# A change to a kernel

A Trainium2 kernel in raw Bass. Each change is traced through the code before it is run; then its result is given, and at the end why.

## The inputs

From the reference program:

~~~python
D_MODEL = 1024
BATCH = 1
SEQ = 512
DEPTH = 2
GRID_W = 64
CTX_LEN = 256
Q_BLOCK = 128
ROPE_BASE = 10000.0
LN_EPS = 1e-6
RMS_EPS = 1e-6
SUBLN_EPS = 1e-5
DA_HEADS = D_MODEL // 256
DA_DIM = 64
DA_VDIM = 2 * DA_DIM
MLA_HEADS = D_MODEL // 256
MLA_Q_RANK = D_MODEL // 4
MLA_KV_RANK = D_MODEL // 8
MLA_NOPE = 64
MLA_ROPE = 32
MLA_VDIM = 64
NA_HEADS = D_MODEL // 256
NA_DIM = 64
NA_KH = 8
NA_KW = 16
D_FF = 4 * D_MODEL
MIX_WIDTH = DA_HEADS * DA_VDIM + MLA_HEADS * MLA_VDIM + NA_HEADS * NA_DIM
IN_SIZES = (DA_HEADS * 2 * DA_DIM, DA_HEADS * 2 * DA_DIM, DA_HEADS * DA_VDIM,
            MLA_Q_RANK, MLA_KV_RANK, MLA_ROPE,
            NA_HEADS * NA_DIM, NA_HEADS * NA_DIM, NA_HEADS * NA_DIM)
IN_WIDTH = sum(IN_SIZES)
DN_ALPHA = (2.0 * DEPTH) ** 0.25
DN_BETA = (8.0 * DEPTH) ** -0.25
kernel_name = 'hybrid_parallel_head_dit_block'
_drawn_inputs = setup_inputs
def setup_inputs(seed: int = 0) -> dict:
    key = jax.random.key(seed)
    ks = jax.random.split(key, 24)
    def nrm(k, shape, s):
        return jax.random.normal(k, shape, jnp.float32) * s
    nl = DEPTH
    return {
        'x': nrm(ks[0], (BATCH, SEQ, D_MODEL), 1.0),
        'c': nrm(ks[1], (BATCH, D_MODEL), 1.0),
        'ctx': nrm(ks[2], (BATCH, CTX_LEN, D_MODEL), 1.0),
        'c_ctx': nrm(ks[3], (D_MODEL,), 1.0),
        'w_mod': nrm(ks[4], (nl, D_MODEL, 6 * D_MODEL), 0.5 * D_MODEL ** -0.5),
        'b_mod': nrm(ks[5], (nl, 6 * D_MODEL), 0.01),
        'w_in': nrm(ks[6], (nl, D_MODEL, IN_WIDTH), D_MODEL ** -0.5),
        'da_lam_q1': nrm(ks[7], (nl, DA_DIM), 0.1),
        'da_lam_k1': nrm(ks[8], (nl, DA_DIM), 0.1),
        'da_lam_q2': nrm(ks[9], (nl, DA_DIM), 0.1),
        'da_lam_k2': nrm(ks[10], (nl, DA_DIM), 0.1),
        'da_subln_g': 1.0 + nrm(ks[11], (nl, DA_VDIM), 0.01),
        'mla_q_norm_g': 1.0 + nrm(ks[12], (nl, MLA_Q_RANK), 0.01),
        'mla_w_uq': nrm(ks[13], (nl, MLA_Q_RANK, MLA_HEADS * (MLA_NOPE + MLA_ROPE)), MLA_Q_RANK ** -0.5),
        'mla_kv_norm_g': 1.0 + nrm(ks[14], (nl, MLA_KV_RANK), 0.01),
        'mla_w_ukv': nrm(ks[15], (nl, MLA_KV_RANK, MLA_HEADS * (MLA_NOPE + MLA_VDIM)), MLA_KV_RANK ** -0.5),
        'na_rpb': nrm(ks[16], (nl, NA_HEADS, 2 * NA_KH - 1, 2 * NA_KW - 1), 0.05),
        'w_out': nrm(ks[17], (nl, MIX_WIDTH, D_MODEL), DN_BETA * MIX_WIDTH ** -0.5),
        'ln1_g': 1.0 + nrm(ks[18], (nl, D_MODEL), 0.01),
        'ln1_b': nrm(ks[19], (nl, D_MODEL), 0.01),
        'w_ff1': nrm(ks[20], (nl, D_MODEL, D_FF), D_MODEL ** -0.5),
        'w_ff2': nrm(ks[21], (nl, D_FF, D_MODEL), DN_BETA * D_FF ** -0.5),
        'ln2_g': 1.0 + nrm(ks[22], (nl, D_MODEL), 0.01),
        'ln2_b': nrm(ks[23], (nl, D_MODEL), 0.01),
    }
def setup_inputs(seed=0):
    import zlib
    import numpy as np
    out = dict(_drawn_inputs(seed))
    spreads = {}
    factors = {'ctx': 3.088,
     'b_mod': 6.405,
     'da_lam_q1': 8.0,
     'da_lam_k1': 8.0,
     'da_lam_q2': 8.0,
     'da_lam_k2': 8.0,
     'da_subln_g': 8.0,
     'mla_q_norm_g': 8.0,
     'mla_w_uq': 7.913,
     'mla_kv_norm_g': 8.0,
     'mla_w_ukv': 3.166,
     'na_rpb': 64.0,
     'ln1_g': 4.079,
     'ln1_b': 4.091,
     'ln2_g': 3.907,
     'ln2_b': 4.03}
    for name, (base, spread) in spreads.items():
        noise = np.random.default_rng([zlib.crc32(name.encode()), seed]).standard_normal(out[name].shape)
        drawn = base * np.exp(spread * noise) if base else spread * noise
        out[name] = __import__('jax').numpy.asarray(drawn.astype(out[name].dtype))
    for name, factor in factors.items():
        out[name] = (out[name] * factor).astype(out[name].dtype)
    return out
~~~

## The kernel

This version passes the check below. Parts that the changes do not touch are left out, as marked.

~~~python
from contextlib import ExitStack
import numpy as np
import concourse.bass as bass
from concourse import mybir
P = 128
F32 = mybir.dt.float32
F32R = mybir.dt.float32r
ALU = mybir.AluOpType
ACT = mybir.ActivationFunctionType
AX = mybir.AxisListType
D = 1024
DEPTH = 2
GRID_W = 64
SEQ = 512
CTX = 256
ROWS = SEQ // GRID_W
TOK = SEQ + CTX
LT = SEQ // P
NT = TOK // P
KT = D // P
HEADS = 4
HD = 64
DA_V = 2 * HD
ROPE = 32
MQ = HD + ROPE
Q_RANK, KV_RANK = D // 4, D // 8
# ... lines 27 to 32 left out
ALPHA = (2.0 * DEPTH) ** 0.25
LN_EPS = 1e-6
RMS_EPS = 1e-6
# ... lines 36 to 38 left out
UW = 256
# ... lines 40 to 49 left out
WMOD_UNITS = 6 * D // UW
MR = 3
WM_FIRST = 2 * D // UW
V_BMOD, V_G1, V_B1, V_G2, V_B2, V_QN, V_KN, V_C, V_CC, V_ROWS = 0, 48, 56, 64, 72, 80, 82, 83, 91, 99
SHIFT1, SCALE1, GATE1, SHIFT2, SCALE2, GATE2 = (8 * i for i in range(6))
SKEW = 64 * 129
def shape_constants():
# ... lines 57 to 59 left out
    row, col = (tok // GRID_W).astype(np.float32), (tok % GRID_W).astype(np.float32)
# ... lines 61 to 77 left out
    c64, s64, r64 = tables(HD, P)
    c32, s32, r32 = tables(ROPE, MQ)
    q = np.arange(P) % GRID_W
    start = np.clip(q - NA_KW // 2, 0, GRID_W - NA_KW)
# ... lines 82 to 88 stand in the diff
    with ctx:
        def sb(name, shape, dt=F32):
            return ctx.enter_context(nc.sbuf_tensor(name, shape, dt))
        def sem(name):
            return ctx.enter_context(nc.semaphore(name))
        xt_hi = sb("xt_hi", [P, KT, TOK], F32R)
# ... lines 95 to 100 left out
        arena = sb("arena", [P, 20480])
        rot64, rot32 = sb("rot64", [P, P]), sb("rot32", [MQ, MQ])
        ident = sb("ident", [P, P])
        mod_rows = sb("mod_rows", [96, P])
        mask = sb("mask", [P, GRID_W])
        vec = [sb(f"vec{l}", [P, V_ROWS]) for l in range(DEPTH)]
# ... lines 107 to 113 stand in the diff
        subln = [sb(f"subln{l}", [P, DA_V]) for l in range(DEPTH)]
        att_st = sb("att_st", [P, 6, 12])
        ln_st = sb("ln_st", [P, NT, 17])
        rms_st = sb("rms_st", [P, 2 * NT])
        rms_eps = sb("rms_eps", [P, 2 * NT])
        rms_inv = sb("rms_inv", [P, 2 * NT])
        neg_half = sb("neg_half", [P, 2 * NT])
        def ar(c, *dims, parts=P):
            n = int(np.prod(dims))
            v = arena[0:parts, c:c + n]
            if len(dims) == 2:
                v = v.rearrange("p (a b) -> p a b", b=dims[1])
            if len(dims) == 3:
                v = v.rearrange("p (a b c) -> p a b c", b=dims[1], c=dims[2])
            return v
# ... lines 129 to 135 stand in the diff
        da_p, da_pt, da_y = ar(9216, 2, 2, TOK), ar(12288, 2, TOK), ar(13824, 2, 512)
        da_o, da_junk = ar(14848, 2, 128), ar(15104, 128)
        ml_q, ml_k, ml_v = ar(0, HEADS, TOK, parts=MQ), ar(3072, HEADS, TOK, parts=MQ), ar(6144, NT, 256)
        ml_rows = ar(15232, NT, Q_RANK + KV_RANK + ROPE)
        ml_cq, ml_ckv, ml_kr = ar(7680, 2, TOK), ar(9216, TOK), ar(9984, TOK)
# ... lines 141 to 153 left out
        psum = ctx.enter_context(nc.psum_tensor("psum", [P, 8 * 512], F32))
        def bank(b, n=512, parts=P, at=0):
            return psum[0:parts, b * 512 + at:b * 512 + at + n]
        y_dram = nc.dram_tensor("y_scratch", [NT, P, HEADS * DA_V], F32).ap()
        x_dram = nc.dram_tensor("x_scratch", [NT, P, D], F32).ap()
        mod_dram = nc.dram_tensor("mod_scratch", [DEPTH, 2, 6 * D], F32).ap()
        skew_dram = nc.dram_tensor("skew_scratch", [DEPTH, HEADS * 15, SKEW], F32).ap()
        pe_phase, act_phase, dve_phase, pool_phase = (sem(n) for n in ("pe_phase", "act_phase", "dve_phase", "pool_phase"))
        raw_landed = [sem("raw_landed0"), sem("raw_landed1")]
        w_hi_ready, w_lo_ready = sem("w_hi_ready"), sem("w_lo_ready")
# ... lines 164 to 170 stand in the diff
        vec_turned, silu_exp, silu_ready, vec_ready = sem("vec_turned"), sem("silu_exp"), sem("silu_ready"), sem("vec_ready")
        modv_ready, mod_rows_landed, mod_turned = sem("modv_ready"), sem("mod_rows_landed"), sem("mod_turned")
# ... lines 173 to 180 left out
            def at(self, n):
                return self.sem, self.base + n
# ... lines 183 to 206 left out
        VU = D // UW
        def wmod_bank(n):
            return 7 if n >= WMOD_UNITS else 6 + n % 2
# ... lines 210 to 213 left out
        IN, ML, AT, YT, OP, LN, FF, BIAS = [], [], [], [], [], [], [], []
# ... lines 215 to 253 left out
        def _(sp):
            def load(u, dst, src):
                if not isinstance(u, int) or u >= 2:
                    sp.wait_ge(w_lo_ready, u - 1)
                return sp.dma_start(dst, src)
            def projection(l, u):
# ... lines 260 to 263 left out
                else:
                    c, n = (u - N_IN) * UW, UW
                    src = A["w_out"][l, :, c:c + n]
                load(g, w_view(w_raw, g, n), src.rearrange("(k p) n -> p k n", p=P)).then_inc(raw_landed[g % 2], 16)
            def b_row(v):
                l, m = v // 6, v % 6
                if v >= 2:
                    sp.wait_ge(mod_stored, 16 * (v - 1))
                if v in (2, 3):
                    sp.wait_ge(first_turned, 1)
                sp.dma_start(mod_row[l][v % 2], A["b_mod"][l, m * D:(m + 1) * D].partition_broadcast(2)).then_inc(b_landed[v % 2], 16)
            def store_row(v):
                l, m = v // 6, v % 6
                sp.wait_ge(row_added, VU * (v + 1))
                if v:
                    sp.wait_ge(mod_stored, 16 * v)
                sp.dma_start(mod_dram[l][:, m * D:(m + 1) * D], mod_row[l][v % 2]).then_inc(mod_stored, 16)
            def wmod(n):
                l, m = n // WMOD_UNITS, n % WMOD_UNITS
                if n % VU == 0 and m >= 2 * VU:
                    b_row(n // VU)
                if n % VU == VU - 1 and m >= 2 * VU - 1 and n != WM_FIRST + VU - 1:
                    store_row(n // VU - 1)
                if n >= MR:
                    sp.wait_ge(wm_used, n - MR + 1)
# ... lines 289 to 294 stand in the diff
                wmod(n)
            b_row(1)
            projection(0, 0)
            for n in range(MR, WM_FIRST):
# ... lines 299 to 312 left out
            for l in range(DEPTH):
# ... lines 314 to 327 left out
                with sp.Fori(0, GROUPS) as i:
                    for k in range(FU):
                        s = (u0 + k) % 2
                        if k < 2:
                            src = A["w_ff1"][l, :, bass.ds(i * GF + k * UW, UW)].rearrange("(k p) n -> p k n", p=P)
                            dst = w_view(w_raw, s)
                        else:
                            src = A["w_ff2"][l, bass.ds(i * GF, GF), (k - 2) * 512:(k - 1) * 512].rearrange("(k p) n -> p k n", p=P)
                            dst = w_view_ff2(w_raw, s)
                        load(i * FU + (u0 + k), dst, src).then_inc(raw_landed[s], 16)
        @block.gpsimd
        def _(pool):
            def end():
# ... lines 341 to 350 stand in the diff
                pool.dma_start(subln[l][:, :], A["da_subln_g"][l].partition_broadcast(P)).then_inc(lamv_landed, 16)
                pool.dma_start(pad[0:HEADS * 15, l, 48:79], A["na_rpb"][l].rearrange("h y x -> (h y) x")).then_inc(pad_landed, 16)
            def skew_tables():
                pool.wait_ge(pad_landed, 16 * DEPTH)
                for l in range(DEPTH):
                    dst = skew_dram[l].rearrange("r (q x) -> r q x", x=129)[:, :, 0:P]
                    src = pad[0:HEADS * 15, l, :].unsqueeze(1).broadcast_to([HEADS * 15, GRID_W, P])
                    pool.dma_start(dst, src).then_inc(skew_written, 16)
                pool.wait_ge(skew_written, 16 * DEPTH)
            def load_mod_rows(i):
                l, first, last = MOD_COLUMNS[i]
                pool.wait_ge(mod_stored, 16 * (6 * l + last // KT))
# ... lines 363 to 367 left out
            def store_y(l):
                s = AT[l][0]
                for qt in range(T_Q[l]):
                    for n in range(HEADS * qt, HEADS * (qt + 1)):
                        st = att_st[:, n % 6, :]
                        pool.wait_ge(*s["mean_square"].at(n + 1))
# ... lines 374 to 379 stand in the diff
                pool.dma_start(gain_row[:, 0, :], A["ln1_g" if w == 0 else "ln2_g"][l].partition_broadcast(P)).then_inc(s["gain_landed"].sem, 16)
                pool.dma_start(gain_row[:, 1, :], A["ln1_b" if w == 0 else "ln2_b"][l].partition_broadcast(P)).then_inc(s["gain_landed"].sem, 16)
            def gate_rows(s, l, w):
                gate = GATE1 if w == 0 else GATE2
                for strm in range(2 if T_Q[l] == NT else 1):
                    pool.dma_start(gate_row[:, strm, :],
                                   mod_dram[l, strm, gate * P:gate * P + D].partition_broadcast(P)).then_inc(s["gate_landed"].sem, 16)
            def residual(s, t, src):
                pool.tensor_tensor(x_res[:, t, :], src[:, t, :], gain_row[:, 0, :], ALU.mult).then_inc(s["res_gained"].sem, 1)
                pool.wait_ge(*s["res_gained"].at(t + 1))
                pool.tensor_tensor(x_res[:, t, :], x_res[:, t, :], gain_row[:, 1, :], ALU.add).then_inc(s["res_ready"].sem, 1)
            def spreads(s, l):
                for t in range(T_Q[l]):
# ... lines 393 to 396 left out
                    pool.tensor_tensor(st[:, 16:17], st[:, 12:13], st[:, 15:16], ALU.mult).then_inc(s["stats"].sem, 1)
            for l in range(DEPTH):
                fence(pool, l, "inA")
                pool.dma_start(cos64, A["k_cos64"]).then_inc(IN[l][0]["tables"].sem, 16)
                pool.dma_start(sin64, A["k_sin64"]).then_inc(IN[l][0]["tables"].sem, 16)
# ... lines 402 to 410 left out
                pool.dma_start(ml_wq[:, :, :], A["mla_w_uq"][l].rearrange("(k p) n -> p k n", p=P)).then_inc(ML[l]["weights"].sem, 16)
# ... lines 412 to 419 stand in the diff
                    for h in range(HEADS):
                        r = h * 15 + 1 - rr
                        src = skew_dram[l, r:r + 14, 63:63 + GRID_W * P].rearrange("j (q k) -> q j k", k=P)[:, :, 0:GRID_W]
                        dst = na_bias[rr * GRID_W:(rr + 1) * GRID_W, h, :].rearrange("p (j k) -> p j k", k=GRID_W)
                        pool.dma_start(dst, src).then_inc(BIAS[l]["landed"].sem, 16)
                pool.wait_ge(*BIAS[l]["landed"].at(16 * 2 * HEADS))
                b3 = na_bias[:, :, :].rearrange("p h (j k) -> p (h j) k", k=GRID_W)
                pool.tensor_tensor(b3, b3, mask[:, :].unsqueeze(1).broadcast_to([P, HEADS * 14, GRID_W]), ALU.add).then_inc(BIAS[l]["ready"].sem, 1)
                end()
                fence(pool, l, "atC")
                for t in range(T_Q[l]):
                    if t:
                        pool.wait_ge(*YT[l]["turned"].at(t))
                    pool.dma_start(y_in, y_dram[t]).then_inc(YT[l]["loaded"].sem, 16)
                end()
                fence(pool, l, "out")
                s = LN[l][0]
                gate_rows(s, l, 0)
                if l:
                    gain_rows(s, l - 1, 1)
                for t in range(T_Q[l]):
                    src = x_dram[t] if l else A["x"][0, t * P:(t + 1) * P, :] if t < LT else A["ctx"][0, (t - LT) * P:(t - LT + 1) * P, :]
# ... lines 442 to 463 left out
                for t in range(T_Q[l]):
# ... lines 465 to 467 left out
                    else:
                        pool.wait_ge(*s["out_gained"].at(t + 1))
                        pool.tensor_tensor(acc[:, t, :], acc[:, t, :], gain_row[:, 1, :], ALU.add).then_inc(s["out_ready"].sem, 1)
# ... lines 471 to 475 left out
        def _(act):
            def end():
                act.drain().then_inc(act_phase, 1)
            def split(u):
                if isinstance(u, int) and u >= DEPTH * N_UNITS:
                    return
                split_at(u % 2, u // 2)
# ... lines 483 to 488 stand in the diff
                if t >= 2:
# ... lines 490 to 496 left out
                act.activation(xt_hi[:, :, t * P:(t + 1) * P], h[:, t % 2, :].rearrange("p (k n) -> p k n", n=P), ACT.Copy).then_inc(s["hi"].sem, 1)
            act.wait_ge(vrow_landed[0], 16 * 9)
            for t in range(NT):
                src = A["x"][0, t * P:(t + 1) * P, :] if t < LT else A["ctx"][0, (t - LT) * P:(t - LT + 1) * P, :]
# ... lines 501 to 508 stand in the diff
            for l in range(DEPTH):
# ... lines 510 to 512 left out
            def in_tile(s, i, psum_bank, parts, raw, dst, scale, ctx_too):
# ... lines 514 to 518 left out
                act.activation(raw[0:parts, i % 2, :], bank(psum_bank, SEQ, parts), ACT.Copy, scale=scale).then_inc(s["raw"].sem, 1)
            def beside(l, g, parts, n):
                s = IN[l][g] if parts else None
                for h in halves_beside(parts, len(ITEMS[l]), n):
# ... lines 523 to 526 left out
                    if kind == "features":
                        c, w = parts[h // 2][3:]
                        dst, sc = (na_q, HD ** -0.5) if u == 8 else (na_k, 1.0)
                        act.activation(dst[:, i, c:c + w], bank(7, w), ACT.Copy, scale=sc).then_inc(s["part_copied"].sem, 1)
                    else:
                        w = IN_UNITS[u][1]
                        dst = ml_rows[:, i, 0:w] if u == 6 else ml_rows[:, i, Q_RANK:Q_RANK + w] if u == 7 else na_v[:, i, :]
# ... lines 534 to 536 left out
            def attention(l, g, nmaps, p, pt, parts, y_hi=None):
# ... lines 538 to 551 left out
                                           accum_out=st[:, 3:4]).then_inc(s["probs"].sem, 1)
                        else:
                            act.activation(p[:, n % 2, m, 0:nk], bank(b, nk), ACT.Exp, bias=st[:, m:m + 1],
                                           accum_out=st[:, 2 + m:3 + m]).then_inc(s["probs"].sem, 1)
                def turned_copy(n):
                    nk = TOK if items[n][0] < LT else CTX
# ... lines 558 to 561 left out
                def values_high(n):
                    qt, h = items[n]
                    r = slice(h % 2 * HD, (h % 2 + 1) * HD)
                    act.wait_ge(*s["mixed_values"].at(n + 1))
                    act.activation(y_hi[r, h // 2, qt * P:(qt + 1) * P], psum[r, 6 * 512:6 * 512 + P], ACT.Copy).then_inc(s["y_hi"].sem, 1)
# ... lines 567 to 571 left out
                for n in range(len(items)):
                    if n + lead < len(items):
                        exps(n + lead)
                    if g == 2 and n % HEADS == 1:
                        t = n // HEADS
                        act.wait_ge(*YT[l]["turned"].at(t + 1))
                        act.activation(xt_hi[:, 0:4, t * P:(t + 1) * P], bank(7).rearrange("p (k n) -> p k n", n=P), ACT.Copy).then_inc(YT[l]["hi"].sem, 1)
                    if n + lead - 1 < len(items):
                        turned_copy(n + lead - 1)
# ... lines 581 to 586 stand in the diff
            for l in range(DEPTH):
                q_ctx = T_Q[l] == NT
                T = T_Q[l]
                fence(act, l, "inA")
                s = IN[l][0]
# ... lines 592 to 597 stand in the diff
                    act.wait_ge(skew_written, 16 * DEPTH)
                for u in range(2):
# ... lines 600 to 605 stand in the diff
                attention(l, 0, 2, da_p, da_pt, ML_PARTS[T])
                end()
                fence(act, l, "inB")
                s, m = IN[l][1], ML[l]
                for t in range(NT):
# ... lines 611 to 617 left out
                    act.activation(ml_ckv[:, tk], bank(b, P, at=2 * P), ACT.Copy, scale=vec[l][:, V_KN:V_KN + 1]).then_inc(m["evacuated"].sem, 1)
# ... lines 619 to 691 left out
        def _(dve):
# ... lines 693 to 695 left out
            def link(ins):
                steps[0] += 1
                ins.then_inc(dve_step, 1)
                dve.wait_ge(dve_step, steps[0])
            def split(u):
                if isinstance(u, int) and u >= DEPTH * N_UNITS:
                    return
                split_at(u, u % 2)
            def split_at(u, slot):
                dve.wait_ge(w_hi_ready, u + 1)
# ... lines 706 to 716 stand in the diff
                link(dve.tensor_copy(modv[l][:, first:last, :], bank(b, 2 * (last - first)).rearrange("p (s n) -> p n s", s=2)))
            def factors(l, w):
                sh, sc = (SHIFT1, SCALE1) if w == 0 else (SHIFT2, SCALE2)
                a, b = mod_a[l][w], mod_b[l][w]
                link(dve.tensor_scalar(a[:, :, :], modv[l][:, sc:sc + KT, :], 1.0, None, ALU.add))
                if w == 0 and l == 0:
                    dve.tensor_copy(b[:, :, :], modv[l][:, sh:sh + KT, :]).then_inc(modv_ready, 1)
# ... lines 724 to 743 left out
            dve.memset(rms_st[:, :], 1.0)
            dve.wait_ge(vec_turned, 1)
            dve.tensor_copy(vec[0][:, :], bank(4, V_ROWS)).then_inc(vec_ready, 1)
# ... lines 747 to 753 stand in the diff
                    split(n // 2 - 2)
            dve.wait_ge(first_turned, 1)
            link(dve.tensor_copy(modv[0][:, 0:2 * KT, :], bank(5, 4 * KT).rearrange("p (n s) -> p n s", s=2)))
            factors(0, 0)
            for t in range(NT):
                modulated(X0, t, 0, 0, h32_first)
                if t >= 1:
                    low(X0, t - 1, h32_first)
            low(X0, NT - 1, h32_first)
            dve.wait_ge(vec_turned, DEPTH)
            dve.tensor_copy(vec[1][:, :], bank(4, V_ROWS)).then_inc(vec_ready, 1)
            dve.wait_ge(lamv_landed, 16 * 5 * DEPTH)
            for l in range(DEPTH):
                link(dve.tensor_tensor_reduce(lam_junk, lamv[:, 4 * l, :], lamv[:, 4 * l + 1, :], 1.0, 0.0, ALU.mult, ALU.add, lam_tmp[:, 2 * l:2 * l + 1]))
                dve.tensor_tensor_reduce(lam_junk, lamv[:, 4 * l + 2, :], lamv[:, 4 * l + 3, :], 1.0, 0.0, ALU.mult, ALU.add, lam_tmp[:, 2 * l + 1:2 * l + 2]).then_inc(lam_dot, 1)
                dve.wait_ge(lam_dot, l + 1)
                dve.tensor_scalar(subln[l][:, :], subln[l][:, :], 1.0 - LAM_INIT[l], None, ALU.mult)
# ... lines 771 to 784 left out
            def mean_squares(l, n):
# ... lines 786 to 797 left out
            def attention(l, g, nmaps, p, y, bias, parts, diag=None, y_hi=None, y_lo=None):
# ... lines 799 to 853 left out
                def sub_norm(n):
                    qt, h = items[n]
# ... lines 856 to 876 left out
                else:
                    for n in range(3):
                        maxima(n)
# ... lines 880 to 885 stand in the diff
                            t = n // HEADS
                            dve.wait_ge(*YT[l]["hi"].at(t + 1))
# ... lines 888 to 890 left out
                        if n + 3 < len(items):
# ... lines 892 to 903 stand in the diff
                    ins = dve.tensor_scalar(r, r, rms_inv[:, k * NT + t:k * NT + t + 1], None, ALU.mult)
                    if k:
                        ins.then_inc(m["normed"].sem, 1)
# ... lines 907 to 913 left out
            def variance(s, t):
# ... lines 915 to 917 left out
                dve.tensor_scalar(st[:, 14:15], st[:, 13:14], LN_EPS, None, ALU.add).then_inc(s["variance"].sem, 1)
            for l in range(DEPTH):
# ... lines 920 to 923 left out
                for i in range(8):
                    dst = da_q[:, i, 0:SEQ] if i < HEADS else da_k[:, i - HEADS, 0:SEQ]
# ... lines 926 to 930 left out
                for n in range(2 * NT):
                    if l == 0 and WM_FIRST + 8 + n < WMOD_UNITS:
                        add_row(WM_FIRST + 8 + n)
                    if n % NT == NT - 1:
                        split(in_unit(l, 4 + n // NT + 2))
# ... lines 936 to 941 stand in the diff
                norm_rows(l, T)
# ... lines 943 to 953 left out
                dve.tensor_tensor(ml_t[r, 0, :], ml_t[r, 0, :], ml_t[r, 1, :], ALU.add).then_inc(s["done"].sem, 1)
# ... lines 955 to 1068 left out
        def _(pe):
            def end():
                pe.drain().then_inc(pe_phase, 1)
            def products(outs, lhs, rhs, start=True, stop=True):
                ks = lhs[0]
                for i, k in enumerate(ks):
                    l_hi, l_lo = lhs[1](k)
                    for n, (a, half) in enumerate(((l_hi, 0), (l_hi, 1), (l_lo, 0))):
                        for c, o in enumerate(outs):
                            ins = pe.matmul(o, a, rhs(k, c)[half], start=start and i == 0 and n == 0,
                                            stop=stop and i == len(ks) - 1 and n == 2)
                return ins
            def turn(s, t, rows):
# ... lines 1082 to 1084 left out
                for k in range(KT):
                    ins = pe.transpose(bank(2 * (t % 2), P, at=k * P), rows[:, k * P:(k + 1) * P], ident[:, :])
                ins.then_inc(s["turned"].sem, 1)
            def wmod_unit(n):
                l, k = n // WMOD_UNITS, n % MR
# ... lines 1090 to 1115 stand in the diff
            pe.wait_ge(vrow_landed[1], 16 * 9)
            pe.wait_ge(vec_ready, 1)
            pe.transpose(bank(4, V_ROWS), vrow[0:V_ROWS, 1, :], ident[0:V_ROWS, 0:V_ROWS]).then_inc(vec_turned, 1)
            pe.wait_ge(const_landed, 16 * 3)
            end()
            def xt(k, c0, n):
                return xt_hi[:, k, c0:c0 + n], xt_lo[:, k, c0:c0 + n]
            def weights_ready(u):
# ... lines 1124 to 1135 left out
            def beside(l, g, parts, n):
                s = IN[l][g] if parts else None
                for h in halves_beside(parts, len(ITEMS[l]), n):
# ... lines 1139 to 1147 left out
                    if kind == "features":
                        c, w = parts[h // 2][3:]
                        ins = products([bank(7, w)], (ks, lambda k: (wh[:, k, i * P:(i + 1) * P], wl[:, k, i * P:(i + 1) * P])),
                                       lambda k, _: xt(k, c, w), start=first, stop=not first)
                    else:
                        ins = products([bank(7, width)], (ks, lambda k: xt(k, i * P, P)), lambda k, _: (wh[:, k, :], wl[:, k, :]),
                                       start=first, stop=not first)
                    if not first:
                        ins.then_inc(s["part"].sem, 1)
            def attention(l, g, nmaps, q, k, v, p, pt, parts, diag=None):
                s = AT[l][g]
                items = ITEMS[l]
                def keys(qt):
                    return (0, TOK) if qt < LT else (SEQ, CTX)
# ... lines 1162 to 1180 stand in the diff
                    if n >= 1:
                        pe.wait_ge(*s["turned_copied"].at(n))
                    for c in range(nk // P):
                        part = p[:, n % 2, 0, c * P:(c + 1) * P]
                        if nmaps == 2:
                            ins = pe.transpose(bank(4, P, at=c * P), part, ident[:, :])
                        else:
                            ins = pe.matmul(bank(4, P, at=c * P), part, diag[:, n % 2, :], start=True, stop=True)
                    ins.then_inc(s["turned"].sem, 1)
                def values(n):
                    qt, h = items[n]
                    k0, nk = keys(qt)
                    pe.wait_ge(*s["turned_copied"].at(n + 1))
                    if n >= 1:
                        pe.wait_ge(*s["mean_square" if nmaps == 2 else "y"].at(n))
                    r = h % 2 * HD
                    for c in range(nk // P):
                        probs, kt = pt[:, n % 2, c * P:(c + 1) * P], k0 // P + c
                        if nmaps == 2:
                            ins = pe.matmul(bank(6, DA_V), probs, v[:, kt, h * DA_V:(h + 1) * DA_V], start=c == 0, stop=c == nk // P - 1)
                        else:
                            ins = pe.matmul(psum[r:r + HD, 6 * 512:6 * 512 + P], v[:, kt, h * HD:(h + 1) * HD], probs, start=c == 0, stop=c == nk // P - 1)
                    ins.then_inc(s["mixed_values"].sem, 1)
                scores(0)
                if nmaps == 1:
                    scores(1)
# ... lines 1207 to 1212 stand in the diff
                        if l == 0:
                            pe.wait_ge(row_added, WMOD_UNITS + n)
                        elif t:
                            pe.wait_ge(*YT[l]["lo"].at(t))
                        for c in range(4):
                            ins = pe.transpose(bank(7, P, at=c * P), y_in[:, c * P:(c + 1) * P], ident[:, :])
                        ins.then_inc(YT[l]["turned"].sem, 1)
# ... lines 1220 to 1229 left out
                    if g == 2 and l == 0:
                        if n % HEADS == 1:
                            pe.wait_ge(*YT[l]["lo"].at(n // HEADS + 1))
                        wmod_unit(WMOD_UNITS + n)
                    if nmaps == 1:
                        values(n)
                    elif n >= 1:
# ... lines 1237 to 1242 stand in the diff
                s = IN[l][0]
                def rotation(i):
# ... lines 1245 to 1248 left out
                for i in range(8):
# ... lines 1250 to 1254 left out
                    feature_tile(u, (i % 2) * P, l, i >= HEADS, 2 * (i % 2)).then_inc(s["tile"].sem, 1)
                    if i >= 1:
# ... lines 1257 to 1262 stand in the diff
                    if t == 0:
                        weights_ready(in_unit(l, 4 + u))
                    if n < 2:
                        pe.wait_ge(*s["done"].at(7 + n))
                    if n >= 2:
                        pe.wait_ge(*s["v_copied"].at(n - 1))
# ... lines 1269 to 1274 stand in the diff
                          da_v, da_p, da_pt, ML_PARTS[T])
                end()
                fence(pe, l, "inB")
                s, m = IN[l][1], ML[l]
# ... lines 1279 to 1411 left out
~~~

## The check

Each version is built for the chip and then run in the instruction-level simulator with its race detector on. The run must end, and the outputs must be finite and agree with the reference within bounds. A version can fail by a data race, a semaphore race, a deadlock, NaN or inf, wrong values, a read of memory that it has not written, or a refusal by the build. The simulator fills memory that was never written with NaN and refuses most reads of bytes that still belong to an earlier tile.

## Change 1, to the kernel above

~~~diff
--- before.py
+++ after.py
@@ -82,7 +82,10 @@
     k = np.arange(GRID_W)[None, :]
     inside = (k >= start[:, None]) & (k < start[:, None] + NA_KW)
     mask = np.where(inside, np.float32(0), np.float32(MASKED)).astype(np.float32)
-    return {"k_cos64": c64, "k_sin64": s64, "k_rot64": r64, "k_cos32": c32, "k_sin32": s32,
+    comb = np.zeros((P, 2), np.float32)
+    for j in range(4):
+        comb[32 * j, 0] = comb[32 * j + 1, 1] = 1.0
+    return {"k_comb": comb, "k_cos64": c64, "k_sin64": s64, "k_rot64": r64, "k_cos32": c32, "k_sin32": s32,
             "k_rot32": r32, "k_mask": mask, "k_ident": np.eye(P, dtype=np.float32)}
 def build(nc, A, out):
     ctx = ExitStack()
@@ -107,7 +110,8 @@
         modv = [sb(f"modv{l}", [P, 48, 2]) for l in range(DEPTH)]
         mod_a = [[sb(f"mod_a{l}{w}", [P, KT, 2]) for w in range(2)] for l in range(DEPTH)]
         mod_b = [[sb(f"mod_b{l}{w}", [P, KT, 2]) for w in range(2)] for l in range(DEPTH)]
-        silu = sb("silu", [P, 2, KT])
+        silu = sb("silu", [P, KT, 32])
+        comb = sb("comb", [P, 2])
         silu_tmp = sb("silu_tmp", [P, 2, KT])
         neg_lam = [sb(f"neg_lam{l}", [P, 1]) for l in range(DEPTH)]
         lam_tmp = sb("lam_tmp", [P, 4])
@@ -129,7 +133,8 @@
         x_first, h32_first = ar(0, NT, D), ar(10240, 2, D)
         vrow, lamv, pad, lam_junk = ar(6144, DEPTH, P), ar(6400, 4 * DEPTH, HD), ar(6912, DEPTH, P), ar(7168, HD)
         wm_rings = [ar(12288, MR, KT, UW), ar(3584, MR, KT, UW)]
-        mod_row = [[ar(c, D, parts=2) for c in cs] for cs in ((18432, 19456), (9728, 19456))]
+        mod_row = [[arena[32 * v:32 * v + 2, c:c + D] for v in range(2)] for c in (18432, 9728)]
+        wm_parts = ar(19456, 2, UW)
         da_q, da_k, da_v = ar(0, HEADS, TOK), ar(3072, HEADS, TOK), ar(6144, NT, HEADS * DA_V)
         da_raw, da_t = ar(9216, 2, SEQ), ar(10240, 2, SEQ)
         cos64, sin64 = ar(11264, SEQ), ar(11776, SEQ)
@@ -164,7 +169,7 @@
         const_landed, ident_landed, lamv_landed, pad_landed = (sem(n) for n in ("const_landed", "ident_landed", "lamv_landed", "pad_landed"))
         vrow_landed = [sem("vrow_landed0"), sem("vrow_landed1")]
         wm_landed = [sem(f"wm_landed{i}") for i in range(MR)]
-        wm_used = sem("wm_used")
+        wm_used, parts_copied, wm_summed = sem("wm_used"), sem("parts_copied"), sem("wm_summed")
         first_turned = sem("first_turned")
         pad_zeroed, skew_written = sem("pad_zeroed"), sem("skew_written")
         b_landed, row_added, mod_stored = [sem("b_landed0"), sem("b_landed1")], sem("row_added"), sem("mod_stored")
@@ -289,6 +294,7 @@
                 sp.dma_start(wm_rings[l][:, n % MR, :, :], A["w_mod"][l, :, m * UW:(m + 1) * UW].rearrange("(k p) n -> p k n", p=P))\
                     .then_inc(wm_landed[n % MR], 16)
             sp.dma_start(ident[:, :], A["k_ident"]).then_inc(ident_landed, 16)
+            sp.dma_start(comb[:, :], A["k_comb"]).then_inc(ident_landed, 16)
             vec_rows(sp, 0)
             b_row(0)
             for n in range(MR):
@@ -341,10 +347,11 @@
                 pool.drain().then_inc(pool_phase, 1)
             pool.memset(pad[:, :, :], 0.0).then_inc(pad_zeroed, 1)
             pool.memset(neg_half[:, :], -0.5).then_inc(pad_zeroed, 1)
+            pool.memset(silu[:, :, :], 0.0).then_inc(pad_zeroed, 1)
             vec_rows(pool, 1)
             for t, name in ((rot64, "k_rot64"), (rot32, "k_rot32"), (mask, "k_mask")):
                 pool.dma_start(t[:, :], A[name]).then_inc(const_landed, 16)
-            pool.wait_ge(pad_zeroed, 2)
+            pool.wait_ge(pad_zeroed, 3)
             for l in range(DEPTH):
                 for i, name in enumerate(("da_lam_q1", "da_lam_k1", "da_lam_q2", "da_lam_k2")):
                     pool.dma_start(lamv[:, 4 * l + i, :], A[name][l].partition_broadcast(P)).then_inc(lamv_landed, 16)
@@ -374,6 +381,8 @@
                         pool.tensor_tensor(st[:, 9:10], st[:, 8:9], neg_half[:, 0:1], ALU.pow).then_inc(s["rms"].sem, 1)
                     pool.wait_ge(*s["y"].at(HEADS * (qt + 1)))
                     pool.dma_start(y_dram[qt], da_y[:, qt % 2, :]).then_inc((s["y_stored0"], s["y_stored1"])[qt % 2].sem, 16)
+                pool.wait_ge(*ML[l]["mean_squares"].at(1))
+                pool.tensor_tensor(rms_inv[:, :], rms_eps[:, :], neg_half[:, :], ALU.pow).then_inc(ML[l]["rms"].sem, 1)
                 for i, q in enumerate((s["y_stored0"], s["y_stored1"])):
                     pool.wait_ge(*q.at(16 * len(range(i, T_Q[l], 2))))
             def gain_rows(s, l, w):
@@ -412,8 +421,6 @@
                 pool.dma_start(ml_wkv[:, :], A["mla_w_ukv"][l]).then_inc(ML[l]["weights"].sem, 16)
                 pool.dma_start(cos32, A["k_cos32"]).then_inc(IN[l][1]["tables"].sem, 16)
                 pool.dma_start(sin32, A["k_sin32"]).then_inc(IN[l][1]["tables"].sem, 16)
-                pool.wait_ge(*ML[l]["mean_squares"].at(1))
-                pool.tensor_tensor(rms_inv[:, :], rms_eps[:, :], neg_half[:, :], ALU.pow).then_inc(ML[l]["rms"].sem, 1)
                 end()
                 fence(pool, l, "atB")
                 for rr in range(2):
@@ -483,6 +490,11 @@
             def split_at(slot, turn):
                 act.wait_ge(raw_landed[slot], (turn + 1) * 16)
                 act.activation(w_hi[:, slot, :], w_raw[:, slot, :], ACT.Copy).then_inc(w_hi_ready, 1)
+            def copy_parts(n):
+                act.wait_ge(wm_used, n + 1)
+                if n >= 2:
+                    act.wait_ge(wm_summed, n - 1)
+                act.activation(wm_parts[:, n % 2, :], bank(wmod_bank(n), UW), ACT.Copy).then_inc(parts_copied, 1)
             def modulated(s, t, l, w, h):
                 strm = 0 if t < LT else 1
                 act.wait_ge(*s["turned"].at(t + 1))
@@ -501,8 +513,10 @@
                 act.dma_start(x_first[:, t, :], src).then_inc(x_first_landed, 16)
             act.wait_ge(vec_ready, 1)
             act.activation(silu_tmp[:, :, :], vec[0][:, V_C:V_ROWS].rearrange("p (s k) -> p s k", k=KT), ACT.Exp, scale=-1.0).then_inc(silu_exp, 1)
-            split(0)
-            split(1)
+            for n in range(WM_FIRST):
+                copy_parts(n)
+                if n in (3, 5):
+                    split(n // 2 - 1)
             act.wait_ge(modv_ready, 1)
             for t in range(NT):
                 modulated(X0, t, 0, 0, h32_first)
@@ -581,6 +595,8 @@
                     beside(l, g + 1, parts, n)
                     if nmaps == 1:
                         values_high(n)
+                    if g == 2 and l == 0:
+                        copy_parts(WMOD_UNITS + n)
             def norm(s, t):
                 act.wait_ge(*s["stats"].at(t + 1))
                 act.activation(acc[:, t, :], acc[:, t, :], ACT.Identity, bias=ln_st[:, t, 16:17], scale=ln_st[:, t, 15:16]).then_inc(s["normed"].sem, 1)
@@ -592,6 +608,8 @@
                 for i in range(8):
                     dst = da_q[:, i, :] if i < HEADS else da_k[:, i - HEADS, :]
                     in_tile(s, i, 2 * (i % 2), P, da_raw, dst, HD ** -0.5 if i < HEADS else 1.0, i >= HEADS or q_ctx)
+                    if l == 0:
+                        copy_parts(WM_FIRST + i)
                     if i % 2:
                         split(in_unit(l, i // 2 + 2))
                 if l == 0:
@@ -600,6 +618,8 @@
                     for t in range(NT):
                         act.wait_ge(*s["v"].at(u * NT + t + 1))
                         act.activation(da_v[:, t, u * UW:(u + 1) * UW], bank(4 + t % 2, UW), ACT.Copy).then_inc(s["v_copied"].sem, 1)
+                        if l == 0 and WM_FIRST + 8 + u * NT + t < WMOD_UNITS:
+                            copy_parts(WM_FIRST + 8 + u * NT + t)
                     split(in_unit(l, 4 + u + 2))
                 end()
                 fence(act, l, "atA")
@@ -706,11 +726,12 @@
                 dve.tensor_tensor(w_lo[:, slot, :], w_raw[:, slot, :], w_hi[:, slot, :].bitcast(F32), ALU.subtract).then_inc(w_lo_ready, 1)
             def add_row(n):
                 l, v = n // WMOD_UNITS, n // VU
-                dve.wait_ge(wm_used, n + 1)
+                dve.wait_ge(wm_summed, n + 1)
                 if n % VU == 0:
                     dve.wait_ge(b_landed[v % 2], 16 * (v // 2 + 1))
                 dst = mod_row[l][v % 2][:, n % VU * UW:(n % VU + 1) * UW]
-                dve.tensor_tensor(dst, bank(wmod_bank(n), UW, 2), dst, ALU.add).then_inc(row_added, 1)
+                r = 32 * (v % 2)
+                dve.tensor_tensor(dst, psum[r:r + 2, wmod_bank(n) * 512 + UW:wmod_bank(n) * 512 + 2 * UW], dst, ALU.add).then_inc(row_added, 1)
             def modulation(i, b):
                 l, first, last = MOD_COLUMNS[i]
                 dve.wait_ge(mod_turned, i + 1)
@@ -747,7 +768,9 @@
             dve.wait_ge(silu_exp, 1)
             link(dve.tensor_scalar(silu_tmp[:, :, :], silu_tmp[:, :, :], 1.0, None, ALU.add))
             link(dve.reciprocal(silu_tmp[:, :, :], silu_tmp[:, :, :]))
-            dve.tensor_tensor(silu[:, :, :], vec[0][:, V_C:V_ROWS].rearrange("p (s k) -> p s k", k=KT), silu_tmp[:, :, :], ALU.mult).then_inc(silu_ready, 1)
+            dve.wait_ge(pad_zeroed, 3)
+            dve.tensor_tensor(silu[:, :, 0:2].rearrange("p k s -> p s k"), vec[0][:, V_C:V_ROWS].rearrange("p (s k) -> p s k", k=KT), silu_tmp[:, :, :],
+                              ALU.mult).then_inc(silu_ready, 1)
             for n in range(WM_FIRST):
                 add_row(n)
                 if n in (4, 6):
@@ -880,6 +903,8 @@
                         if n < 2:
                             scale(n)
                     for n in range(len(items)):
+                        if g == 2 and l == 0 and n:
+                            add_row(WMOD_UNITS + n - 1)
                         if n + 2 < len(items):
                             scale(n + 2)
                         if g == 2 and n % HEADS == 1:
@@ -892,12 +917,11 @@
                             maxima(n + 3)
                         values_low(n)
                         beside(l, parts, n)
-                        if g == 2 and l == 0:
-                            add_row(WMOD_UNITS + n)
+                    if g == 2 and l == 0:
+                        add_row(2 * WMOD_UNITS - 1)
             def norm_rows(l, n_q):
                 m = ML[l]
                 parts = [(k, c, w, t) for t in range(NT) for k, c, w in ((0, 0, Q_RANK), (1, Q_RANK, KV_RANK)) if k or t < n_q]
-                dve.tensor_scalar(rms_eps[:, :], rms_st[:, :], RMS_EPS, None, ALU.add).then_inc(m["mean_squares"].sem, 1)
                 dve.wait_ge(*m["rms"].at(1))
                 for k, c, w, t in parts:
                     r = ml_rows[:, t, c:c + w]
@@ -936,6 +960,7 @@
                 end()
                 fence(dve, l, "atA")
                 attention(l, 0, 2, da_p, da_y, None, ML_PARTS[T])
+                dve.tensor_scalar(rms_eps[:, :], rms_st[:, :], RMS_EPS, None, ALU.add).then_inc(ML[l]["mean_squares"].sem, 1)
                 end()
                 fence(dve, l, "inB")
                 s, m = IN[l][1], ML[l]
@@ -1090,26 +1115,35 @@
                 pe.wait_ge(wm_landed[k], 16 * (n // MR + 1))
                 if n >= 2:
                     pe.wait_ge(row_added, n if n >= WMOD_UNITS else n - 1)
+                b = wmod_bank(n) * 512
                 for kt in range(KT):
-                    ins = pe.matmul(bank(wmod_bank(n), UW, 2), silu[:, :, kt], wm_rings[l][:, k, kt, :], start=kt == 0, stop=kt == KT - 1)
+                    j = 32 * (kt % 4)
+                    ins = pe.matmul(psum[j:j + 32, b:b + UW], silu[:, kt, :], wm_rings[l][:, k, kt, :], start=kt < 4, stop=kt >= 4)
                 ins.then_inc(wm_used, 1)
+            def sum_parts(n):
+                pe.wait_ge(parts_copied, n + 1)
+                r, b = 32 * (n // VU % 2), wmod_bank(n) * 512 + UW
+                pe.matmul(psum[r:r + 2, b:b + UW], comb[:, :], wm_parts[:, n % 2, :], start=True, stop=True).then_inc(wm_summed, 1)
             def turn_mod_rows(i, b):
                 n = 2 * (MOD_COLUMNS[i][2] - MOD_COLUMNS[i][1])
                 pe.wait_ge(mod_rows_landed, 32 * (i + 1))
                 pe.transpose(bank(b, n), mod_rows[0:n, :], ident[0:n, 0:n]).then_inc(mod_turned, 1)
-            pe.wait_ge(ident_landed, 16)
+            pe.wait_ge(ident_landed, 32)
             pe.wait_ge(vrow_landed[0], 16 * 9)
             pe.transpose(bank(4, V_ROWS), vrow[0:V_ROWS, 0, :], ident[0:V_ROWS, 0:V_ROWS]).then_inc(vec_turned, 1)
             pe.wait_ge(silu_ready, 1)
             for n in range(WM_FIRST):
                 wmod_unit(n)
+                if n:
+                    sum_parts(n - 1)
+            sum_parts(WM_FIRST - 1)
             pe.wait_ge(x_first_landed, 16 * NT)
             for t in range(2):
                 turn(X0, t, x_first[:, t, :])
             for v in range(2):
                 pe.wait_ge(row_added, VU * (v + 1))
                 for k in range(KT):
-                    ins = pe.transpose(bank(5, 2, at=2 * (v * KT + k)), mod_row[0][v][:, k * P:(k + 1) * P], ident[0:2, 0:2])
+                    ins = pe.transpose(bank(5, 2, at=2 * (v * KT + k)), mod_row[0][v][:, k * P:(k + 1) * P], ident[32 * v:32 * v + 2, 32 * v:32 * v + 2])
             ins.then_inc(first_turned, 1)
             for t in range(2, NT):
                 turn(X0, t, x_first[:, t, :])
@@ -1162,19 +1196,23 @@
                 def scores(n):
                     qt, h = items[n]
                     k0, nk = keys(qt)
-                    for m in range(nmaps):
-                        if nmaps == 2:
-                            b = 2 * m
-                            if n >= 1:
-                                pe.wait_ge(*s["probs"].at(2 * (n - 1) + m + 1))
-                        else:
-                            b = 2 * (n % 2)
-                            if n >= 2:
-                                pe.wait_ge(*s["probs"].at(n - 1))
+                    if nmaps == 2:
+                        if n >= 1:
+                            pe.wait_ge(*s["probs"].at(2 * n))
                         for c in range(0, nk, 512):
                             w = min(512, nk - c)
-                            ins = pe.matmul(bank(b, w, at=c), q(h, m)[:, qt * P:(qt + 1) * P], k(h, m)[:, k0 + c:k0 + c + w], start=True, stop=True)
-                        ins.then_inc(s["scores"].sem, 1)
+                            for m in range(2):
+                                ins = pe.matmul(bank(2 * m, w, at=c), q(h, m)[:, qt * P:(qt + 1) * P], k(h, m)[:, k0 + c:k0 + c + w], start=True, stop=True)
+                                if c + w == nk:
+                                    ins.then_inc(s["scores"].sem, 1)
+                        return
+                    b = 2 * (n % 2)
+                    if n >= 2:
+                        pe.wait_ge(*s["probs"].at(n - 1))
+                    for c in range(0, nk, 512):
+                        w = min(512, nk - c)
+                        ins = pe.matmul(bank(b, w, at=c), q(h, 0)[:, qt * P:(qt + 1) * P], k(h, 0)[:, k0 + c:k0 + c + w], start=True, stop=True)
+                    ins.then_inc(s["scores"].sem, 1)
                 def turn_probs(n):
                     _, nk = keys(items[n][0])
                     pe.wait_ge(*s["mixed" if nmaps == 2 else "scaled"].at(n + 1))
@@ -1207,6 +1245,8 @@
                     turn_probs(0)
                     scores(2)
                 for n in range(len(items)):
+                    if g == 2 and l == 0 and n:
+                        sum_parts(WMOD_UNITS + n - 1)
                     if g == 2 and n % HEADS == 1:
                         t = n // HEADS
                         pe.wait_ge(*YT[l]["loaded"].at(16 * (t + 1)))
@@ -1237,6 +1277,8 @@
                         values(n - 1)
                 if nmaps == 2:
                     values(len(items) - 1)
+                if g == 2 and l == 0:
+                    sum_parts(2 * WMOD_UNITS - 1)
             for l in range(DEPTH):
                 T = T_Q[l]
                 fence(pe, l, "inA")
@@ -1257,6 +1299,8 @@
                         rotation(i - 1)
                     if l == 0:
                         wmod_unit(WM_FIRST + i)
+                        if i:
+                            sum_parts(WM_FIRST + i - 1)
                 rotation(7)
                 for n in range(2 * NT):
                     u, t = n // NT, n % NT
@@ -1269,6 +1313,8 @@
                     row_tile(in_unit(l, 4 + u), t, UW, bank(4 + t % 2, UW)).then_inc(s["v"].sem, 1)
                     if l == 0 and WM_FIRST + 8 + n < WMOD_UNITS:
                         wmod_unit(WM_FIRST + 8 + n)
+                    if l == 0 and WM_FIRST + 8 + n <= WMOD_UNITS:
+                        sum_parts(WM_FIRST + 7 + n)
                 end()
                 fence(pe, l, "atA")
                 attention(l, 0, 2, lambda h, m: da_q[m * HD:(m + 1) * HD, h, :], lambda h, m: da_k[m * HD:(m + 1) * HD, h, :],
~~~

### Trace

1. The diff, hunk by hunk.
 - Constants: new `k_comb` [128,2], ones at rows 32j (column 0) and 32j+1 (column 1).
 - `silu` becomes [P,KT,32]; `comb` is added.
 - `mod_row` slots move to partitions 0-1 and 32-33 of columns 18432 (layer 0) or 9728 (layer 1). `wm_parts` takes columns 19456..19967.
 - New semaphores `parts_copied`, `wm_summed`. `ident_landed` now carries two DMAs.
 - Pool clears `silu`; the `pad_zeroed` wait is 3. The Pool `pow` for `rms_inv` moves into `store_y`, and DVE's `rms_eps` moves to the end of attention 0.
 - ACT gains `copy_parts`, and the first splits move inside its loop.
 - DVE `add_row` reads bank columns 256..511 after `wm_summed`; in group 2 it lags one item.
 - PE: `wmod_unit` uses four column tiles, `sum_parts` is new, the first transposes read partition 32v, and two-map scores interleave.

2. `silu` and `comb`. Pool clears all of `silu`. DVE runs `dve.wait_ge(pad_zeroed, 3)`, writes columns 0:2, then signals `silu_ready`, which PE waits for. So columns 2..31 are zeros, not NaN. `comb` and `ident` are two DMAs of 16, and PE waits 32, the full total. Any other wait on `ident_landed` would be in left-out lines; none is printed. Closed on the printed code.

3. Arithmetic of a unit. kt=0..3 write quadrants 0..3 with `start=kt < 4`; kt=4..7 return to the same quadrants without start. Would the start in quadrant 1 erase quadrant 0's sum? The Trainium skill's PSUM page puts the cleared region at bank × written quadrants, so it would not. Rows 32j and 32j+1 hold partials of the two streams, and `comb` sums the four pairs. All 128 rows copied by ACT were written by PE, since each product has 32 output rows. Values agree with the old eight-term sum.

4. Does the sum matmul destroy live data? It starts at columns 256..511 of the same bank, after `parts_copied` n+1. It clears bits, but unit n is already complete and copied. The next unit there opens with start. Closed.

5. Slots and banks, first trips. Unit 0 uses bank 6, unit 1 bank 7, then sum 0. Unit 2 waits `row_added` 1, which add 0 supplies after `wm_summed` 1; sum 0 is already issued. Copy 2 overwrites `wm_parts` slot 0 after `wm_summed` 1, so sum 0 has read it. In one bank the chain is PE unit, ACT copy, PE sum, DVE add, next PE unit, each with a semaphore. No two engines share the bank unordered.

6. Can ACT's moved splits stall the start? ACT does copies 0..3, split 0, copies 4 and 5, split 1. While ACT is held at split 1, DVE can reach `row_added` 6 and PE can issue unit 7. The load for split 1 is in left-out SP lines. The passing DVE already stopped at split 1 after row 6, so that load cannot depend on `row_added` 8. SP's printed waits nearby need at most `row_added` 4 for row 0. DVE's split 0 at n=4 follows ACT's, which precedes copy 4. No cycle appears.

7. Projection phase. At i, PE issues tile i, rotation i-1, unit 8+i and sum 7+i. Add 8+i needs sum 8+i in PE trip i+1, where unit 9+i waits only `row_added` 8+i, given by add 7+i. At i=7 the sum is left over: n=0 of the next loop issues sum 15 after unit 16, and unit 16 waits `row_added` 15. At n=1 the wait is `done` 8, available after DVE's eighth tile; sum 16 follows. At n=7 unit 23 and sum 22 go out; n=8 issues only sum 23. ACT copies 16..23 beside v copies 0..7. Counts match.

8. Group 2, units 24..47, all in bank 7. At n=1 PE issues sum 24, then waits `row_added` 25 before the y transposes. DVE adds row 24 at the top of trip 1. PE then waits for `lo` and writes unit 25, which also waits `row_added` 25. ACT copies unit 25 after `values_high(1)`, behind PE's `values(1)`. Trip 2 sums it. Last: unit 47 at n=23, then sum 47 and `add_row(47)` after the loops. SP's row 6 store at n=31 needs `row_added` 28, given in trip 4. The prefetch lines are partly unseen; the printed order has no cycle.

9. Arena. Is the wider `wm_parts` over someone? Layer 0's ring ends at 18432 and the rows at 19456; the old second row held 19456..20479. Layer 1's second row joins columns the first already held. The new partitions rest on left-out group 2 views and on unseen issue lines for rows 6 and 7. The printed code shows no overlap.

10. Scores. Maps write banks 0,2 then 1,3; increments stay map 0, then map 1. The wait `probs` 2n covers both maps of item n-1, and neither waits for the scores of item n. The row halves use different banks. Closed.

11. RMS move. Pool waits `mean_squares` 1 after its last y store is issued; DVE gives it after attention 0, and DVE's next wait for `rms` comes later. No cycle. The removed order is `end()` and the fence between the last `rms_st` write and its read. The Trainium skill's VectorE page warns that the pipeline drain does not protect a same-engine read. Whether the last write is covered by a step or by a later `rms` wait is in left-out lines; this stays a residue.

12. First transposes. `mod_row[0][0]` is on row tile 0 and `mod_row[0][1]` on row tile 32, both into bank 5. The only thing between them is `row_added` 8, which does not wait for the earlier transposes. The Trainium skill's PSUM page says different row tiles must not write one bank at the same time. The outputs are disjoint columns on one engine, and the TensorE page has matmuls start and end in program order with tile overlap. Alignment is legal: both operands start at partition 32. Whether the simulator counts row tiles of one engine as a conflict is not shown, so the danger stays open.

13. Weighing. Handshake counts, slots and flags close on every trip run. Two residues remain: row tiles in bank 5, and the unseen last `rms_st` write; either would be reported as a race. The riskiest new access that closes is ACT's overwrite of `wm_parts`, held by `act.wait_ge(wm_summed, n - 1)`. The forecast is a pass, with a race as the chief alternative.

Verdict before the run: it passes the check (chance of passing: 66 in 100).

### Result

The version failed with a data race.

~~~text
PsumBankConflict: PSUM bank conflict (core 0): PE WRITE(psum) and the earlier PE WRITE(psum) both use PSUM bank 5, partitions 0-31, and nothing orders them: the earlier instruction is PE instruction #97 and engine PE is only synchronized with PE instructions through #73. PSUM collision: two Tensor Engine matmuls from different row tiles (stationary operands at SBUF partitions 0 and 32, tiling mode 32x128) write the same PSUM bank quadrant (partitions 0-127 and 0-127) without ordering. The PE array runs different row tiles of one tiling mode concurrently; on trn2 this is NRT error 1004 (PSUM_COLLISION) at 4 or more fp32 columns per matmul and silently wrong sums at 1-2 columns.
Prior Instruction I-6438 :  PE Matmult out=[dt.float32@psum_set+2574:[[4096, 128], [1, 2]]] in=[dt.float32@ident_set:[[128, 2], [1, 2]], dt.float32@arena_set+19328:[[20480, 2], [1, 128]]] start_tensor_calc=True stop_tensor_calc=True is_transpose=True tile_size=(32, 128) tile_position=(0, 0) 
Current Instruction I-6440 :  PE Matmult wait:S[row_added]>=8 out=[dt.float32@psum_set+2576:[[4096, 128], [1, 2]]] in=[dt.float32@ident_set+4128:[[128, 2], [1, 2]], dt.float32@arena_set+673792:[[20480, 2], [1, 128]]] start_tensor_calc=True stop_tensor_calc=True is_transpose=True tile_size=(32, 128) tile_position=(32, 0) 
~~~

## Trying a fix

Step 12 found it: PE #97 (I-6438, `mod_row[0][0]`, k=7, row tile 0) and I-6440 (`mod_row[0][1]`, k=0, row tile 32) write bank 5; `row_added` 8 synchronizes PE only through #73. A PE wait on the last slot 0 transpose supplies the missing order.

~~~diff
--- before.py
+++ after.py
@@ -171,5 +171,5 @@
         wm_landed = [sem(f"wm_landed{i}") for i in range(MR)]
         wm_used, parts_copied, wm_summed = sem("wm_used"), sem("parts_copied"), sem("wm_summed")
-        first_turned = sem("first_turned")
+        first_turned, slot_turned = sem("first_turned"), sem("slot_turned")
         pad_zeroed, skew_written = sem("pad_zeroed"), sem("skew_written")
         b_landed, row_added, mod_stored = [sem("b_landed0"), sem("b_landed1")], sem("row_added"), sem("mod_stored")
@@ -1143,6 +1143,10 @@
             for v in range(2):
                 pe.wait_ge(row_added, VU * (v + 1))
+                if v:
+                    pe.wait_ge(slot_turned, 1)
                 for k in range(KT):
                     ins = pe.transpose(bank(5, 2, at=2 * (v * KT + k)), mod_row[0][v][:, k * P:(k + 1) * P], ident[32 * v:32 * v + 2, 32 * v:32 * v + 2])
+                if not v:
+                    ins.then_inc(slot_turned, 1)
             ins.then_inc(first_turned, 1)
             for t in range(2, NT):
~~~

The increment sits on the last of eight transposes from row tile 0, and PE waits for it before the first from row tile 32, so bank 5 never has both in flight. The count is one, the producer precedes the waiter, and `first_turned` keeps its meaning. One more semaphore is taken. The main risk is a later fault hidden so far, above all the read of `rms_st` now made before the drain and fence. Chance of passing: 77 in 100.

The patched version failed with a data race.

~~~text
RaceCondition: Single-core race (core 0)
WRITE(arena) without proper synchronization with prior op READ(arena) that updates mod_stored to 192, but this WRITE only waited on mod_stored >= 160. Both are SDMA packets (numbered per (queue, engine) ring, over the whole run, in the order their producers registered them): prior is packets on HWDGE queue of SP (qSPDynamicHW) engines 0,1 (#95 on engine 0); current is packets on SWDGE queue 0 (qPoolDynamic) engines 0,1,2,3,4,5,6,7,8,9,10,11,12,13,14,15 (#59 on engine 0): different DMA queues, and nothing but a waited semaphore orders packets across queues. Remedy: wait the earlier DMA's semaph [cut]
[cut]
~~~

### A second try, on top of the first

The bank 5 report is gone, so the first cause held; a fault hidden behind it now shows. SP's prior read raises `mod_stored` to 192 = 16 * 12, so it is `store_row(11)`. The Pool DMA's count is 160: `b_row(11)` waits 16 * 10 and its landing reaches DVE, likely then Pool through `fence(pool, l, "out")`. The change moved `mod_row[1][1]` from column 19456 to 9728. Row 10 already lay there, but load 47 follows its store on SP's rings, and its writes come after that store's reads; the last store has no such load that Pool's out-phase DMAs wait for. Pool must count all 192 before its out-phase DMAs; one wait after that fence covers `gate_rows`, `gain_rows` and the residual loads. The Pool target is cut off, so this place is likely, not shown.

~~~diff
--- before.py
+++ after.py
@@ -441,4 +441,5 @@
                 end()
                 fence(pool, l, "out")
+                pool.wait_ge(mod_stored, 16 * 6 * DEPTH)
                 s = LN[l][0]
                 gate_rows(s, l, 0)
~~~

Twelve stores of 16 make 192, so the wait closes only when row 11 has been read out; layer 1 finds it already met. Row 11 needs `row_added` 48, which DVE gives before its drain, so the fence does not hold it back. The risks are an unseen SP load before that store that needs Pool's out phase, a writer on another engine that does not follow Pool, and the `rms_st` read. Chance of passing: 72 in 100.

The patched version passed the check.

The run confirms that the two waits satisfy the check; the patched version was not run on a chip. Together they cure both faults. The `slot_turned` wait gives up the overlap of the two row tiles. The Pool wait holds every out-phase DMA in layer 0, perhaps more than the reported write needed. That the write belongs to that phase, the route of the count 160, and "the last store has no such load" are guesses at left-out lines.

## Why change 1 failed

The deciding rule is stated by both the message and the Trainium skill's PSUM page: different row tiles must not write one bank at the same time, and software must order them. Disjoint columns do not exempt them. In the earlier passing kernel both slots lay on partitions 0-1, hence one row tile.

The second fault is one of lifetime. A buffer may be overwritten only after the last DMA that reads it. Within one ring a later packet's write comes after an earlier packet's read, but nothing is ordered across queues, so a Pool DMA has to be ordered after the SP store's reads by a waited semaphore; the patch waits for the store's full count. Before the change, slot 1 of layer 1's rows lay at columns 19456 to 20479, which it shared with slot 1 of layer 0 and not with slot 0 of its own layer.

A chip is exposed too: that page reports silently wrong sums at 1-2 columns, the width here. These transposes were not run on one.

The trace in hindsight. Step 12 went wrong in its weighing. It reached the exact site and cited the rule, then left the danger open, weighing against it: "The outputs are disjoint columns on one engine". It also leaned on matmuls starting and ending in program order. Neither lifts the rule: the PSUM page makes it about the bank, names two TensorE writes expressly, and puts the duty on software. The row-tile overlap on the TensorE page is the hazard itself. The printed `arena[32 * v:32 * v + 2, c:c + D]` and `bank(5, ...)` settled it, so step 13 should have ranked a race first.

Step 9 looked at the overlap of views and, for time, at the "unseen issue lines for rows 6 and 7". It did not ask when the last store out of the moved slot, row 11, finishes reading, and the second race was there. So "Two residues remain" in step 13 left one out.

Step 11's residue, the moved `rms_eps` line, is not a reported fault; the patched version leaves that move in place and passed. The recounted numbers of steps 5 to 8 hold.

To carry over. When a change moves a matmul or transpose operand to another 32-partition start, list which PSUM banks each row tile writes: two row tiles of one tiling mode in one bank quadrant need an ordering or separate banks, even on disjoint columns of one engine. When it moves a buffer that a DMA reads, find that DMA's last read and the next writer of the new bytes, and check that the writer is ordered after that read, for instance by a wait for the DMA's full count, or by a wait for a later DMA whose writes follow that read on each ring it used.
